# A change to a kernel

A Trainium2 kernel in raw Bass. Each change is traced through the code before it is run; then its result is given, and at the end why.

## The inputs

From the reference program:

~~~python
D_MODEL = 1024
BATCH = 1
SEQ = 1024
DEPTH = 2
GRID_W = 64
HEAD_DIM = 64
N_BRANCH = 4
BRANCH_W = 256
Q_BLOCK = 128
ROPE_THETA = 10000.0
EPS = 1e-6
NEG_INF = -1e30
MLA_HEADS = 4
MLA_Q_LORA = 256
MLA_KV_LORA = 128
MLA_NOPE = 64
MLA_ROPE = 32
MLA_V = 64
GQA_HEADS = 4
GQA_KV_HEADS = 2
DIL_PATTERNS = ((128, 1), (512, 4), (2048, 16))
DIL_GROUPS = 3
DIL_HEADS = 4
WIN_HEADS = 4
WIN_KV_HEADS = 2
WIN_HALF = 128
WIN_BLOCK = 128
T5_BUCKETS = 32
T5_MAX_DIST = 1024
T5_HEADS = DIL_GROUPS * DIL_HEADS + WIN_HEADS
IN_WIDTHS = (
    MLA_Q_LORA, MLA_KV_LORA, MLA_ROPE,
    GQA_HEADS * HEAD_DIM, GQA_KV_HEADS * HEAD_DIM, GQA_KV_HEADS * HEAD_DIM,
    DIL_GROUPS * DIL_HEADS * HEAD_DIM, DIL_GROUPS * DIL_HEADS * HEAD_DIM, DIL_GROUPS * DIL_HEADS * HEAD_DIM,
    WIN_HEADS * HEAD_DIM, WIN_KV_HEADS * HEAD_DIM, WIN_KV_HEADS * HEAD_DIM,
    N_BRANCH * BRANCH_W,
    N_BRANCH * D_MODEL,
)
IN_WIDTH = sum(IN_WIDTHS)
_drawn_inputs = setup_inputs
def setup_inputs(seed: int = 0) -> dict:
    key = jax.random.key(seed)
    ks = jax.random.split(key, 16)
    f32 = jnp.float32
    def nrm(k, shape, scale):
        return jax.random.normal(k, shape, f32) * scale
    def gain(k, shape):
        return 1.0 + 0.05 * jax.random.normal(k, shape, f32)
    return {
        "x": nrm(ks[0], (BATCH, SEQ, D_MODEL), 1.0),
        "norm_g": gain(ks[1], (DEPTH, D_MODEL)),
        "w_in": nrm(ks[2], (DEPTH, D_MODEL, IN_WIDTH), D_MODEL ** -0.5),
        "mla_q_norm_g": gain(ks[3], (DEPTH, MLA_Q_LORA)),
        "mla_kv_norm_g": gain(ks[4], (DEPTH, MLA_KV_LORA)),
        "w_mla_q_up": nrm(ks[5], (DEPTH, MLA_Q_LORA, MLA_HEADS * (MLA_NOPE + MLA_ROPE)), MLA_Q_LORA ** -0.5),
        "w_mla_kv_up": nrm(ks[6], (DEPTH, MLA_KV_LORA, MLA_HEADS * (MLA_NOPE + MLA_V)), MLA_KV_LORA ** -0.5),
        "gqa_q_norm_g": gain(ks[7], (DEPTH, HEAD_DIM)),
        "gqa_k_norm_g": gain(ks[8], (DEPTH, HEAD_DIM)),
        "win_sink": nrm(ks[9], (DEPTH, WIN_HEADS), 0.5),
        "t5_table": nrm(ks[10], (T5_BUCKETS, T5_HEADS), 0.2),
        "w_branch": nrm(ks[11], (DEPTH, N_BRANCH, BRANCH_W, D_MODEL), BRANCH_W ** -0.5),
        "w_out": nrm(ks[12], (DEPTH, D_MODEL, D_MODEL), D_MODEL ** -0.5),
        "final_norm_g": gain(ks[13], (D_MODEL,)),
    }
def setup_inputs(seed=0):
    import zlib
    import numpy as np
    out = dict(_drawn_inputs(seed))
    spreads = {}
    factors = {'norm_g': 6.371,
     'mla_q_norm_g': 8.0,
     'mla_kv_norm_g': 8.0,
     'gqa_q_norm_g': 8.0,
     'gqa_k_norm_g': 8.0,
     'win_sink': 8.0,
     't5_table': 4.069}
    for name, (base, spread) in spreads.items():
        noise = np.random.default_rng([zlib.crc32(name.encode()), seed]).standard_normal(out[name].shape)
        drawn = base * np.exp(spread * noise) if base else spread * noise
        out[name] = jnp.asarray(drawn.astype(out[name].dtype))
    for name, factor in factors.items():
        out[name] = (out[name] * factor).astype(out[name].dtype)
    return out
~~~

## The kernel

This version passes the check below. Parts that the changes do not touch are left out, as marked.

~~~python
from contextlib import ExitStack
import numpy as np
import concourse.bass as bass
from concourse import mybir
F32 = mybir.dt.float32
F32R = mybir.dt.float32r
ALU = mybir.AluOpType
ACT = mybir.ActivationFunctionType
AX = mybir.AxisListType
P = 128
S = 1024
D = 1024
DEPTH = 2
ST = S // P
KC = D // P
HALF = 512
NB = 4
BW = 256
BC = BW // P
HD = 64
HEADS = 4
EPS = 1e-6
# ... lines 23 to 25 left out
A_Q, A_KV, A_KR = 256, 128, 32
A_W = A_Q + A_KV + A_KR
# ... lines 28 to 58 left out
    for kind, ((half, dilation), stride) in enumerate(zip(PATTERNS + ((WIN, 1),), STRIDES + (1,))):
# ... lines 60 to 85 left out
    def settle(self):
        self.eng.wait_ge(self.sem, self.n)
def build(nc, x, norm_g, w_in, q_norm_g, kv_norm_g, w_q_up, w_kv_up, gqa_q_g, gqa_k_g, win_sink,
          t5_table, w_branch, w_out, final_g, c_onehot, c_mask, c_rope_a, c_rope_b, c_ident,
          out):
    with ExitStack() as ctx:
        def sb(name, shape, dt=F32):
            return ctx.enter_context(nc.sbuf_tensor(name, shape, dt))
# ... lines 94 to 103 left out
        xh = sb("xh", [P, KC, S], F32R)
        xl = sb("xl", [P, KC, S], F32R)
# ... lines 106 to 108 left out
        acc_m = acc[:, :].rearrange("p (k s) -> p k s", k=KC)
        ak_high, ak_rest = (acc_split[:, o:o + 4 * S].rearrange("p (h s) -> p h s", h=HEADS) for o in (0, 4 * S))
        rows_split = lent("rows_split", [P, 12 * P])
# ... lines 112 to 114 left out
        dil_late = lent("dil_late", [P, 4 * GROUPS * HEADS * REC], F32)
        maskrow = lent("maskrow", [HEADS, 4, TOEP], F32)
        yh = sb("yh", [P, BC, S], F32R)
        toep_rows = lent("toep_rows", [HEADS, 4, TOEP], F32)
        yl = sb("yl", [P, BC, S], F32R)
# ... lines 120 to 126 left out
        gs_split = lent("gs_split", [P, BC, S])
        gs = sb("gs", [P, BC, S])
# ... lines 129 to 133 left out
        araw = att[:, 4096 - ST * A_W:].rearrange("p (t c) -> p t c", t=ST)
# ... lines 135 to 139 left out
        pt_split = lent("pt_split", [P, 2 * HALF])
# ... lines 141 to 146 left out
        bk_stack = sb("bk_stack", [P, 2, 2, S], F32R)
# ... lines 148 to 158 left out
        A_RING = 4
# ... lines 160 to 170 left out
        halfpow = sb("halfpow", [P, 64])
        stat = sb("stat", [P, 64])
        var = sb("var", [P, 64])
        rstd = sb("rstd", [P, 64])
        cst = sb("cst", [P, 4, 2, REC])
        U_MAX = 32
        mx = sb("mx", [P, U_MAX])
        nm = sb("nm", [P, U_MAX])
        ssum = sb("ssum", [P, U_MAX])
# ... lines 180 to 187 stand in the diff
        prob_flat = prob[:, :, :].rearrange("p b n -> p (b n)")
        pt_flat = ptsb[:, :, :].rearrange("p b n -> p (b n)")
        onehot = gs[0:T5_BUCKETS, :, :].rearrange("b c s -> b (c s)").rearrange("b (k o) -> b k o", k=4)
# ... lines 191 to 209 left out
        pair_out = pt_flat[:, 0:4 * P].rearrange("p (b n) -> p b n", b=2)
        xg = att[:, 0:2 * S].rearrange("p (b k t) -> p b k t", b=2, k=KC)
# ... lines 212 to 217 stand in the diff
        consts_in = sem("consts_in")
        ident_in = sem("ident_in")
# ... lines 220 to 238 left out
        var_set = each_layer("var_set")
        rstd_set = each_layer("rstd_set")
# ... lines 241 to 243 left out
        xh_set = each_layer("xh_set")
        xl_set = each_layer("xl_set")
# ... lines 246 to 251 left out
        silu_done = each_layer("silu_done")
        t_ready = each_layer("t_ready")
        t_freed_dve = each_layer("t_freed_dve")
# ... lines 255 to 257 left out
        cq_set = each_layer("cq_set")
# ... lines 259 to 265 left out
        lg_ready = each_layer("lg_ready")
# ... lines 267 to 275 left out
        yn_set = each_layer("yn_set")
# ... lines 277 to 280 left out
        yh_set = each_layer("yh_set")
        yl_set = each_layer("yl_set")
        mg_ready = each_layer("mg_ready")
        sig_set = each_layer("sig_set")
        mg_done = each_layer("mg_done")
        gates_done = each_layer("gates_done")
        gates_ahead = each_layer("gates_ahead")
# ... lines 288 to 290 left out
        dve_chain = sem("dve_chain")
# ... lines 292 to 299 left out
        tiles = []
# ... lines 301 to 303 left out
        tgroups = []
# ... lines 305 to 309 left out
        def wait_tbank(eng, g, l):
            if g >= 2:
                who, n = tgroups[g - 2]
                eng.wait_ge((t_freed_dve if who == "dve" else t_freed_act)[l], n)
        units = []
# ... lines 315 to 334 left out
        branches = []
        for n in range(NB):
# ... lines 337 to 365 left out
            elif n == 2:
                for g, r in enumerate(STRIDES):
                    L = S // r
# ... lines 369 to 446 left out
        def plan_units(u0, u1, y_by_tile, passes=()):
# ... lines 448 to 550 left out
        def freed(l, f):
            signal, count = fill_freed_at[f]
            return signal[l], count
# ... lines 554 to 558 left out
        def inc(ins, signal, n=1):
            ins.then_inc(signal, n)
# ... lines 561 to 680 left out
                    for t in p["tiles"]:
# ... lines 682 to 714 left out
        def _(pe):
# ... lines 716 to 721 left out
            for l in range(DEPTH):
# ... lines 723 to 730 left out
                def by_channel(dst, t, half, ks=range(KC), act=None):
                    toks = slice(half * HALF, (half + 1) * HALF)
                    ah, al = act or (xh, xl)
# ... lines 734 to 737 left out
                def window_tokens(w, r):
                    c, k0, m = w
                    lo = c + r * k0
                    return vT[:, lo:lo + r * (m - 1) + 1:r]
                def wait_fill(f):
                    if fill_bank[f] in fill_bank[:f]:
                        before = f - 1 - fill_bank[:f][::-1].index(fill_bank[f])
                        pe.wait_ge(*freed(l, before))
# ... lines 746 to 748 left out
                def one_product(dst, t, half, m, ks=range(KC), act=None):
                    i, form = divmod(m, 3)
                    k = ks[i]
                    toks = slice(half * HALF, (half + 1) * HALF)
                    w = (wh, wh, wl)[form][:, t % 2, k, :]
                    ah, al = act or (xh, xl)
# ... lines 755 to 766 left out
                def value_transposes(p, v):
                    g, idx, rows = p["v_groups"][v]
                    if v == 0:
                        pe.wait_ge(*freed(l, p["fill"] + (5 if "g" in p else 7)))
# ... lines 771 to 776 left out
                def wait_operands(p):
                    if "g" not in p:
                        pe.wait_ge(t_freed_act[l], tgroups[p["v_groups"][-1][0]][1])
                    pe.wait_ge(*freed(l, p["fill"] + (3 if "g" in p else 5)))
                    pe.wait_ge(stack_twice[l], 4 * fill_copy[p["fill"] + 1][2])
                    if p is branches[2]["passes"][0]:
                        pe.wait_ge(*freed(l, p["fill"] + 5))
                def merge_part(m0, m1):
                    mms = 3 * WSLOT
                    for m in range(m0, m1):
                        h, i = divmod(m, mms)
                        t = branches[2]["merge_tiles"][h // 2]
                        count = 4 * KC + h
                        if i == 0:
                            pe.wait_ge(w_split[l], t + 1)
                            if h:
                                pe.wait_ge(sig_set[l], count)
                        if i == FILL_MMS and h:
                            pe.wait_ge(mg_done[l], count)
                        if i < FILL_MMS:
                            one_product(ps[:, 2, :], t, h % 2, i)
                        else:
                            ins = one_product(ps[:, 3, :], t, h % 2, i - FILL_MMS, range(KC, WSLOT), (yh, yl))
                            if i == mms - 1:
                                inc(ins, mg_ready[l])
                def tok_step(t, kk, st, bank, w):
# ... lines 803 to 809 stand in the diff
                        pe.matmul(dst, ah, bl, start=False, stop=False, skip_group_check=True)
                        ins = pe.matmul(dst, al, bh, start=False, stop=last, skip_group_check=True)
                    return ins
                def tok_product(tt, w, enter, ready, banks=range(ST), ahead=0, kks_ahead=2):
# ... lines 814 to 831 left out
                def tok_ahead(st):
                    if l:
                        pe.wait_ge(out_added[l - 1], ST + 4 + st + 1)
                    pe.wait_ge(xl_set[l], st + 1)
                    for kk in range(2):
                        pe.wait_ge(w_split[l], tok_a[kk] + 1)
# ... lines 838 to 871 left out
                def values(s, u0):
# ... lines 873 to 878 left out
                    for g, chunks in u["groups"]:
                        who, count = tgroups[g]
                        pe.wait_ge(t_freed_dve[l] if who == "dve" else t_freed_act[l], count)
# ... lines 882 to 899 left out
                def dense_attention(b):
                    u0, u1 = b["span"]
                    y = iter(b["y"])
                    for s, begun, paired, tiles_of in dense_steps(b):
                        for st in tiles_of(s - 6):
# ... lines 905 to 910 stand in the diff
                        if paired(s - 4):
                            pair = (s - 4) // 2
                            pe.wait_ge(pair_emptied[l], pair + 1)
                            for e, v in enumerate(pair_units(pair)):
# ... lines 915 to 918 left out
                        if paired(s - 3):
# ... lines 920 to 922 left out
                            pe.wait_ge(t_freed_dve[l], tgroups[u["groups"][-1][0]][1])
# ... lines 924 to 946 left out
                def enter_a(kk, st):
                    if kk == 0:
                        pe.wait_ge(xl_set[l], st + 1)
                tok_product(tok_a, A_W, enter_a, tok_ready[l], A_BANKS, AHEAD)
                merged = 0
                for b in branches:
# ... lines 953 to 958 left out
                    for i, t in enumerate(b["gate_tiles"] if n == 1 else []):
                        pe.wait_ge(w_split[l], t + 1)
                        for half in range(2):
                            pe.wait_ge(mg_done[l], merged - 3 + 2 * i + half)
                            fill(f + 2 * i + half, t, half)
                    if n == 3:
                        def dilated_y(half):
                            pe.wait_ge(yn_set[l], half + 1)
                            for st in range(half * 4, half * 4 + 4):
                                y_transposes(branches[2]["y"][st], yc[:, half, st % 4, :])
                        for j, t in enumerate(p["tiles"]):
# ... lines 970 to 978 left out
                    for j, t in enumerate(p["tiles"]):
# ... lines 980 to 982 left out
                        for half in range(2):
                            if n == 2 and j < 2:
                                pe.wait_ge(mg_done[l], merged - 3 + 2 * j + half)
                            fill(f + 2 * j + half, t, half)
                    if n == 3:
                        for i, t in enumerate(b["gate_tiles"]):
                            pe.wait_ge(w_split[l], t + 1)
                            for half in range(2):
                                fill(b["gate_fill"] + 2 * i + half, t, half)
# ... lines 992 to 998 stand in the diff
                            fills_part(b["gate_fill"], b["gate_tiles"], PREP_PART * s, PREP_PART * (s + 1))
                            if s < ST:
                                g = b["prep"]["cq", s]
                                pe.wait_ge(cq_set[l], s + 1)
# ... lines 1003 to 1007 left out
                            if 0 <= s - 1 < ST:
                                i = s - 1
                                pe.wait_ge(t_freed_dve[l], tgroups[b["prep"]["cq", i]][1])
# ... lines 1011 to 1030 left out
                    if n < 2:
                        if n == 0:
# ... lines 1033 to 1039 stand in the diff
                            pe.wait_ge(yl_set[l], 2 * 3)
                    if n < 2:
                        dense_attention(b)
                    y = iter(b["y"])
                    ring = units[u0]["ring"]
                    lt, lv, ly = lags(u0)
                    keys_tile = branches[3]["passes"][0]["tiles"][:1]
                    if n >= 2:
                        for s in range(u0, u1 + ly):
                            k, i = divmod(s - u0, 16)
                            if s < u1:
                                if n == 2 and k and i == 0:
                                    wait_operands(b["passes"][k])
# ... lines 1053 to 1058 stand in the diff
                                values(s - lv, u0)
                            if u0 <= s - lt < u1:
# ... lines 1061 to 1068 left out
                                    fills_part(b["gate_fill"], b["gate_tiles"] + keys_tile, GATE_PART * i, GATE_PART * (i + 1))
                            if n == 2 and s >= u1:
                                m = GATE_PART * 16 + TAIL_PART * (s - u1)
                                fills_part(b["gate_fill"], b["gate_tiles"] + keys_tile, m, m + TAIL_PART)
# ... lines 1073 to 1087 left out
                    if n == 3:
                        pe.wait_ge(mg_done[l], merged)
                    pe.wait_ge(exp_done[l], b["passes"][-1]["units"][1])
                    last_y = b["y"][-1]
                    pe.wait_ge(t_freed_dve[l], tgroups[last_y][1])
# ... lines 1093 to 1097 left out
                    for i, t in enumerate(b["merge_tiles"]):
                        pe.wait_ge(w_split[l], t + 1)
                        for half in range(2):
                            if merged % 16 >= 4:
                                pe.wait_ge(mg_done[l], merged - 3)
# ... lines 1103 to 1106 left out
                            if i == 0:
                                pe.wait_ge(yl_set[l], 2 * n + half + 1)
                            if merged % 16 >= 2:
                                pe.wait_ge(mg_done[l], merged - 1)
# ... lines 1111 to 1121 left out
                def enter_out(kk, st):
                    if kk == 0 and st not in (4, 5):
                        pe.wait_ge(mg_done[l], merged + (st - 3 if st < 4 else st - 7))
                    if st == 0:
                        pe.wait_ge(xl_set[l], ST + 2 * kk + 2)
                tok_product(out_tiles[:4], HALF, enter_out, out_ready[l])
                for st in range(ST):
                    bank = 4 + st % 4
                    pe.wait_ge(out_added[l], bank + 1 if st < 4 else ST + st - 3)
                    toks = slice(st * P, (st + 1) * P)
                    for kk in range(4):
# ... lines 1133 to 1139 stand in the diff
                            ins = pe.matmul(ps[:, bank, :], al, bh, start=False, stop=kk == 3 and k == 1)
                    inc(ins, out_ready[l])
# ... lines 1142 to 1144 left out
        def _(act):
# ... lines 1146 to 1162 left out
            chain = Chain(act, act_chain)
            rows_normed(0)
            for l in range(DEPTH):
# ... lines 1166 to 1208 left out
                def empty_fill(p, j, n):
# ... lines 1210 to 1213 left out
                    bank = ps[:, fill_bank[f], :]
# ... lines 1215 to 1218 left out
                    for e in range(2):
                        own = slice(e * HD, (e + 1) * HD)
                        high = stack_at(p, kind, j, e)[0]
                        inc(act.activation(place(high[own, :]), seen(bank[own, :]), ACT.Copy,
                                           scale=-SCALE if kind == "q" else 1.0), stack_high[l])
                def empty_values(p, v, n):
                    g, idx, rows = p["v_groups"][v]
# ... lines 1226 to 1233 stand in the diff
                def silu_sigmoid(b, j):
                    f = b["gate_fill"] + j
                    c, half = divmod(j, 2)
                    if b["n"] == 3:
                        act.wait_ge(yl_set[l], 2 * 2 + half + 1)
                    act.wait_ge(fill_ready[l], f + 1)
                    inc(act.activation(gs[:, c, half * HALF:(half + 1) * HALF], ps[:, fill_bank[f], :],
# ... lines 1241 to 1250 stand in the diff
                for b in branches:
                    n = b["n"]
                    if n in (1, 2):
                        act.wait_ge(mg_done[l], merged)
                    if n == 1:
                        for j in range(2 * BC):
                            silu_sigmoid(b, j)
                    p = b["passes"][0]
                    if n == 2:
                        for j in range(2 * len(p["tiles"])):
                            empty_fill(p, j, n)
                    if n == 3:
                        split_high(2)
                        for j in (6, 7):
                            empty_fill(p, j, n)
                        for j in range(2):
# ... lines 1267 to 1271 left out
                    if n == 0:
                        for s in range(1, ST + 4):
# ... lines 1274 to 1289 left out
                            if 0 <= s - 3 < ST:
# ... lines 1291 to 1294 left out
                                toks = slice(i * P, (i + 1) * P)
# ... lines 1296 to 1303 left out
                    lt, lv, ly = lags(u0)
                    if n < 2:
# ... lines 1306 to 1310 left out
                        for s, begun, paired, _ in dense_steps(b):
# ... lines 1312 to 1315 left out
                            if paired(s - 3):
                                pair = (s - 3) // 2
                                act.wait_ge(pair_ready[l], pair + 1)
                                if pair >= 2:
                                    act.wait_ge(pv_done[l], 2 * pair - 2)
# ... lines 1321 to 1349 left out
                                for j in range(2 * len(after["tiles"])):
                                    if i == emptied_in(j):
                                        empty_fill(after, j, n)
                    if n == 2:
                        act.wait_ge(lg_ready[l], u1)
                        for j in range(2):
                            empty_fill(branches[3]["passes"][0], j, 3)
                        for half in range(2):
                            act.wait_ge(dil_diff[l], half + 1)
                            inc(act.activation(d_exp, d_arg, ACT.Exp), dil_exp[l])
                            act.wait_ge(yn_set[l], 1)
                            for j in range(2 + 2 * half, 4 + 2 * half):
                                empty_fill(branches[3]["passes"][0], j, 3)
# ... lines 1363 to 1381 stand in the diff
                            for g, high in zip(branches[1]["prep"][st], (bq_stack, bk_stack[:, :, 0, :])):
                                act.wait_ge(t_ready[l], g + 1)
                                c = high.shape[1]
# ... lines 1385 to 1391 stand in the diff
        def _(dve):
            dve.memset(halfpow[:, :], -0.5).then_inc(halfpow_set, 1)
            dve.wait_ge(consts_in, 16 * 3)
            dve.tensor_scalar(table, table, -1.0, None, ALU.mult).then_inc(table_negated, 1)
            dve.wait_ge(toep_made, 4)
            dve.tensor_tensor(toep_rows[:, :, :], ps[0:HEADS, 0:4, :], maskrow[:, :, :], ALU.add).then_inc(toep_masked, 1)
            dve.wait_ge(ident_in, 16)
            dve.tensor_tensor(fold[:, :], ident[:, 0:HD], ident[:, HD:2 * HD], ALU.add).then_inc(fold_set, 1)
            def row_gains(m, st):
# ... lines 1401 to 1403 left out
                if st >= 2:
                    dve.wait_ge(xh_set[m], st - 1)
                    dve.wait_ge(xl_set[m], st - 1)
# ... lines 1407 to 1413 left out
            def row_rests(m, st):
                toks = slice(st * P, (st + 1) * P)
                dve.wait_ge(xh_set[m], st + 1)
# ... lines 1417 to 1426 left out
            chain = Chain(dve, dve_chain)
# ... lines 1428 to 1434 left out
            for l in range(DEPTH):
                def step(ins):
                    chain.add(ins)
                    chain.settle()
# ... lines 1439 to 1450 stand in the diff
                    if u["who"] == "act":
# ... lines 1452 to 1460 left out
                    if s - u["ring"] >= u0:
                        dve.wait_ge(t_ready[l], units[s - u["ring"]]["groups"][-1][0] + 1)
# ... lines 1463 to 1493 left out
                    inc(dve.tensor_scalar(yn[:, u["st"] % 2, h * HD:(h + 1) * HD], u["o"],
                                          rs[:, s % U_MAX:s % U_MAX + 1], None, ALU.mult), o_freed_dve[l])
                def gated(g, st):
                    toks = slice(st * P, (st + 1) * P)
# ... lines 1498 to 1501 left out
                for st in range(ST):
                    dve.wait_ge(tok_freed[l], st + 1)
                    if st >= 1:
                        chain.settle()
                    chain.add(dve.tensor_tensor_reduce(
                        prob_flat[:, 0:A_Q], araw[:, st, 0:A_Q], araw[:, st, 0:A_Q], 1.0 / A_Q, 0.0, ALU.mult, ALU.add,
                        stat[:, 2 * st:2 * st + 1]))
# ... lines 1509 to 1516 stand in the diff
                    dve.wait_ge(silu_set[l], b["n"] * 2 * BC + j + 1)
                    inc(dve.tensor_tensor(gs[:, c, toks], ps[:, fill_bank[b["gate_fill"] + j], :], gs[:, c, toks],
                                          ALU.mult), silu_done[l])
                def stack_rests(p, f):
# ... lines 1521 to 1524 left out
                    _, count, _ = fill_copy[f]
                    place, seen = fill_tokens(p, half)
                    bank = ps[:, fill_bank[f], :]
                    base = STACKS_B + 2 * (count - 1)
                    for e in range(2):
                        own, other = slice(e * HD, (e + 1) * HD), slice((1 - e) * HD, (2 - e) * HD)
                        high, rest = stack_at(p, kind, j, e)
                        dve.wait_ge(stack_high[l], base + e + 1)
                        if kind == "q":
                            ins = dve.scalar_tensor_tensor(place(rest[other, :]), seen(bank[own, :]), -SCALE,
                                                           place(high[own, :].bitcast(F32)), ALU.mult, ALU.subtract)
                            continue
                        ins = dve.tensor_tensor(place(rest[own, :]), seen(bank[own, :]),
                                                place(high[own, :].bitcast(F32)), ALU.subtract)
# ... lines 1539 to 1549 stand in the diff
                        step(dve.tensor_tensor(sg, ps[:, bank, :], sg, ALU.mult))
                        inc(dve.tensor_tensor(dst, dst, sg, ALU.add), mg_done[l])
                merged = 0
                for b in branches:
                    n = b["n"]
                    if n in (1, 3):
# ... lines 1556 to 1567 stand in the diff
                            if s < ST:
                                g = b["prep"]["cq", s]
# ... lines 1570 to 1607 left out
                            if 0 <= s - 3 < ST:
                                i = s - 3
                                g = b["prep"]["k", i]
                                toks = slice(i * P, (i + 1) * P)
                                dve.wait_ge(ak_set[l], i + 1)
# ... lines 1613 to 1618 stand in the diff
                    y = iter(b["y"])
                    lt, lv, ly = lags(u0)
                    def rest_part(x, part):
                        g = units[x]["groups"][part][0]
                        dve.wait_ge(pt_high[l], 2 * x + part + 1)
                        slot, some = x % SLOTS, slice(4 * part, 4 * part + 4)
                        inc(dve.tensor_tensor(pt_slots[:, slot, 1, some, :],
# ... lines 1626 to 1631 stand in the diff
                            maxima(s, u0)
                        if paired(s - 5):
# ... lines 1634 to 1641 left out
                    if n >= 2:
                        for s in range(u0, u1 + ly):
# ... lines 1644 to 1649 left out
                            if u0 <= s - lt < u1:
                                for g, chunks in units[s - lt]["groups"]:
                                    if tgroups[g][0] == "dve":
# ... lines 1653 to 1656 left out
                                        while i < len(chunks):
# ... lines 1658 to 1660 left out
                                            ins = dve.tensor_copy(ptsb[0:m, pg % 2, i * P:k * P],
                                                                  ps[0:m, 4 + g % 2, i * P:k * P])
# ... lines 1663 to 1668 stand in the diff
                                h = (s - u0) // 2 - 1
                                merge_product(4 * KC + h, h, 3, sig_mid[:, h % 2, :])
# ... lines 1671 to 1673 left out
                                for j in range(2 * len(after["tiles"])):
# ... lines 1675 to 1680 left out
                    if n == 2:
# ... lines 1682 to 1684 left out
                        for half in range(2):
# ... lines 1686 to 1692 left out
                            for g in range(GROUPS):
                                ins = dve.tensor_tensor(d_arg4[:, g], d_min, field(g, HD), ALU.subtract)
# ... lines 1695 to 1715 left out
                                    stack_rests(windowed, f)
                            for st in range(half * 4, half * 4 + 4):
# ... lines 1718 to 1728 stand in the diff
                    if n == 0:
                        for st in range(ST):
# ... lines 1731 to 1733 left out
                    for i in range(2 * KC):
                        c, half = divmod(i, 2)
                        if n == 0 and half == 0 and c < 4:
# ... lines 1737 to 1740 left out
                            for st in (2 * c, 2 * c + 1):
                                step(dve.tensor_tensor(b_cos, b_rows[st], b_rows[st], ALU.mult))
                                step(dve.tensor_reduce(stat[:, 6 * st:6 * st + 6],
# ... lines 1744 to 1750 stand in the diff
                                    return a.rearrange("p (h c) -> p h c", h=6)
                                def part(a, x1):
# ... lines 1753 to 1772 left out
                                    dve.wait_ge(t_ready[l], branches[1]["prep"][st - 1][1] + 1)
                                over = [P, 6, 2, HD]
# ... lines 1775 to 1782 stand in the diff
                            st = i - KC
                            gq, gk = branches[1]["prep"][st]
                            toks = slice(st * P, (st + 1) * P)
                            dve.wait_ge(stack_high[l], 2 * st + 1)
                            rest = bq_stack[HD:, :, toks]
                            inc(dve.tensor_tensor(rest, ps[HD:, 4 + gq % 2, :].rearrange("p (c t) -> p c t", c=HEADS),
                                                  rest.bitcast(F32), ALU.subtract), t_freed_dve[l])
                            dve.wait_ge(stack_high[l], 2 * st + 2)
# ... lines 1791 to 1797 stand in the diff
                    dve.wait_ge(x_in[st], 16 * (l + 2))
                    dve.wait_ge(out_ready[l], st + 1)
                    inc(dve.tensor_tensor(dst, ps[:, st, :], dst, ALU.add), out_added[l])
# ... lines 1801 to 1814 left out
        def _(pool):
# ... lines 1816 to 1819 left out
            for l in range(DEPTH):
                highs = 2 if l else 0
                ahead_tiles = branches[1]["merge_tiles"][:2] + branches[3]["merge_tiles"][:1]
                def split_ahead(t):
# ... lines 1824 to 1826 left out
                    raw, high, rest = (a[:, t % 2, :, 0:w] for a in (wraw2, wh2, wl2))
# ... lines 1828 to 1830 left out
                def split(t):
                    nonlocal highs
                    source, parts, branch, kk = tiles[t]
                    w = sum(p[1] for p in parts)
                    pool.wait_ge(raw_in[t % 2], 16 * loads_by(t, l))
                    late = t in out_tiles[4:]
# ... lines 1837 to 1841 left out
                    elif t - 2 in ahead_tiles:
                        pool.wait_ge(gates_ahead[l], 2 * ahead_tiles.index(t - 2) + 2)
                        parts = [tuple(a[:, t % 2, k, 0:w] for a in (wraw, wh, wl))
                                 for k in (slice(0, KC), slice(KC, WSLOT))]
# ... lines 1846 to 1853 stand in the diff
                            pool.wait_ge(gates_done[l], 1)
# ... lines 1855 to 1859 left out
                        ins = pool.tensor_tensor(rest, raw, high.bitcast(F32), ALU.subtract)
                    inc(ins, w_split[l])
                def power(i, lo, hi):
                    pool.wait_ge(var_set[l], i + 1)
                    inc(pool.tensor_tensor(rstd[:, lo:hi], var[:, lo:hi], halfpow[:, lo:hi], ALU.pow), rstd_set[l])
                twices = 0
                def keys_twice(p):
                    nonlocal twices
                    pool.wait_ge(w_split[l], splits)
                    for f in range(p["fill"], p["fill"] + 2):
                        pool.wait_ge(*freed(l, f))
# ... lines 1871 to 1877 left out
                twice_after = {p["tiles"][0] + (2 if "g" in p else 3): p for b in branches[2:] for p in b["passes"]}
                def queries(pair):
                    st, h = pair // HEADS * 2, pair % HEADS
                    ring = aq_ring[pair % A_RING]
                    src = aqT[0:QA, h, st * P:(st + 2) * P]
                    pool.wait_ge(t_freed_act[l], tgroups[branches[0]["prep"]["q", st + 1]][1])
                    if pair == A_RING // 2:
                        pool.wait_ge(up_ready[l], ST)
                    if pair >= A_RING:
                        pool.wait_ge(lg_ready[l], 2 * (pair - A_RING) + 2)
                    inc(pool.tensor_copy(ring[0:QA, 0, :], src), aq_high[l])
                    pool.wait_ge(aq_high[l], pair + 1)
                    inc(pool.tensor_tensor(ring[0:QA, 1, :], src, ring[0:QA, 0, :].bitcast(F32), ALU.subtract), aq_set[l])
                tok_b = branches[1]["tok_tiles"]
                for t in range(len(tiles)):
# ... lines 1893 to 1904 left out
                    if t == tok_b[1]:
                        for pair in range(A_RING, 2 * ST):
                            queries(pair)
                    splits = t + 1
# ... lines 1909 to 1917 stand in the diff
                for st in range(ST):
# ... lines 1919 to 1934 left out
~~~

## The check

Each version is built for the chip and then run in the instruction-level simulator with its race detector on. The run must end, and the outputs must be finite and agree with the reference within bounds. A version can fail by a data race, a semaphore race, a deadlock, NaN or inf, wrong values, a read of memory that it has not written, or a refusal by the build. The simulator fills memory that was never written with NaN and refuses most reads of bytes that still belong to an earlier tile.

## Change 1, to the kernel above

~~~diff
--- before.py
+++ after.py
@@ -180,8 +180,11 @@
         rs = sb("rs", [P, U_MAX])
         vT = prob[:, 1, :]
         late_w = [[a.rearrange("p (k c) -> p k c", k=2) for a in pair]
-                  for pair in [(bk_stack[:, i, 0, :], bk_stack[:, i, 1, :]) for i in range(2)] +
+                  for pair in [(gs_split[:, 0, :], gs_split[:, 1, :]), (pt_split[:, :], rows_split[:, 0:S])] +
                   [(y[:, 0, :], y[:, 1, :]) for y in (yh, yl)]]
+        merged_parts = [(bk_stack[:, k, 0, :], bk_stack[:, k, 1, :]) if k < 2 else (xh[:, k, :], xl[:, k, :])
+                        for k in range(KC)]
+        x_parts = [(xh[:, k, :], xl[:, k, :]) for k in range(KC)]
         wraw2 = wraw[:, :, 0:KC, :].rearrange("p b (k x) c -> p b k (x c)", k=2)
         wh2 = wh[:, :, 0:KC, :].rearrange("p b (k x) c -> p b k (x c)", k=2)
         wl2 = wl[:, :, 0:KC, :].rearrange("p b (k x) c -> p b k (x c)", k=2)
@@ -212,6 +215,7 @@
         sig = gs[:, :, :].rearrange("p c s -> p (c s)").rearrange("p (b n) -> p b n", b=4)
         fin_g = att[:, 0:D]
         squares = att[:, 2 * S:4 * S].rearrange("p (b n) -> p b n", b=2)
+        warm = sb("warm", [P, 1])
         ps = ctx.enter_context(nc.psum_tensor("ps", [P, 8, HALF], F32))
         def each_layer(name, n=DEPTH):
             return [sem(f"{name}_{i}") for i in range(n)]
@@ -803,7 +807,7 @@
                     toks = slice(st * P, (st + 1) * P)
                     dst = ps[:, bank, 0:w]
                     for k in range(2):
-                        ah, al = xh[:, 2 * kk + k, toks], xl[:, 2 * kk + k, toks]
+                        ah, al = (a[:, toks] for a in (merged_parts if tiles[t][0] == "out" else x_parts)[2 * kk + k])
                         bh, bl = wh2[:, t % 2, k, 0:w], wl2[:, t % 2, k, 0:w]
                         first, last = kk == 0 and k == 0, kk == 3 and k == 1
                         pe.matmul(dst, ah, bh, start=first, stop=False, skip_group_check=True)
@@ -905,6 +909,8 @@
                             pe.wait_ge(o_freed_dve[l], units[s - 6]["o_count"])
                             y_transposes(next(y), yn[:, st % 2, :])
                         if begun(s):
+                            if s == u0 + 1:
+                                pe.wait_ge(*freed(l, b["gate_fill"] + 3))
                             if s - 2 >= u0:
                                 pe.wait_ge(exp_done[l], s - 1)
                             logits(s)
@@ -992,7 +998,7 @@
                             if i == 0:
                                 for v in range(len(p["v_groups"])):
                                     value_transposes(p, v)
-                        pe.wait_ge(silu_done[l], 4 * 2 * BC)
+                        pe.wait_ge(*freed(l, b["gate_fill"] + 1))
                     if n == 0:
                         pe.wait_ge(upw_in, 32 * (l + 1))
                         for s in range(ST + 3):
@@ -1033,7 +1039,7 @@
                             pe.wait_ge(t_freed_dve[l], tgroups[b["prep"]["k", ST - 1]][1])
                         else:
                             pe.wait_ge(t_freed_dve[l], tgroups[b["prep"][ST - 1][1]][1])
-                        pe.wait_ge(*freed(l, p["fill_end"] - 1))
+                        pe.wait_ge(*freed(l, b["gate_fill"] + 1))
                     else:
                         wait_operands(p)
                         if n == 3:
@@ -1053,6 +1059,8 @@
                                 if s - 2 >= u0:
                                     pe.wait_ge(nm_set[l], s - 1)
                                 logits(s)
+                            if n == 3 and s - lv == u0:
+                                pe.wait_ge(*freed(l, b["gate_fill"] + 3))
                             if u0 <= s - lv < u1:
                                 if n == 2 and (s - lv - u0) % 16 == 0:
                                     pe.wait_ge(t_freed_act[l], tgroups[b["passes"][(s - lv - u0) // 16]["v_groups"][-1][0]][1])
@@ -1133,7 +1141,7 @@
                         if st == 0:
                             pe.wait_ge(w_split[l], out_tiles[4 + kk] + 1)
                         for k in range(2):
-                            ah, al = xh[:, 2 * kk + k, toks], xl[:, 2 * kk + k, toks]
+                            ah, al = (a[:, toks] for a in merged_parts[2 * kk + k])
                             bh, bl = late_w[kk][0][:, k, :], late_w[kk][1][:, k, :]
                             pe.matmul(ps[:, bank, :], ah, bh, start=kk == 0 and k == 0, stop=False)
                             pe.matmul(ps[:, bank, :], ah, bl, start=False, stop=False)
@@ -1226,8 +1234,11 @@
                     dst = cv[p["hp"]] if n == 2 else bv
                     empty_group(g, dst[0:rows, idx[0]:idx[0] + len(idx), :],
                                 ps[0:rows, 4 + g % 2, 0:len(idx) * P].rearrange("p (t c) -> p t c", c=P))
-                def merge_gate(count, bank, dst, ring):
-                    act.wait_ge(mg_ready[l], count + 1)
+                def merge_gate(count, bank, dst, ring, ahead=0):
+                    if ahead:
+                        act.wait_ge(gates_ahead[l], ahead)
+                    else:
+                        act.wait_ge(mg_ready[l], count + 1)
                     if count % 16 >= ring:
                         act.wait_ge(mg_done[l], count + 1 - ring)
                     inc(act.activation(dst, ps[:, bank, :], ACT.Sigmoid), sig_set[l])
@@ -1241,10 +1252,10 @@
                                        ACT.Sigmoid), silu_set[l])
                 def merged_high(k):
                     act.wait_ge(mg_done[l], 6 * KC + 2 * k + 2)
-                    inc(act.activation(xh[:, k, :], acc_m[:, k, :], ACT.Copy), xh_set[l])
-                def split_high(n):
-                    act.wait_ge(t_freed_dve[l], tgroups[branches[n]["y"][-1]][1])
-                    for half in range(2):
+                    inc(act.activation(merged_parts[k][0], acc_m[:, k, :], ACT.Copy), xh_set[l])
+                def split_high(n, halves=range(2)):
+                    for half in halves:
+                        act.wait_ge(t_freed_dve[l], tgroups[branches[n]["y"][4 * half + 3]][1])
                         toks = slice(half * HALF, (half + 1) * HALF)
                         inc(act.activation(yh[:, :, toks], gs[:, :, toks], ACT.Copy), yh_set[l])
                 merged = 0
@@ -1363,19 +1374,22 @@
                     if n == 2:
                         merged += 2 * KC
                         continue
-                    split_high(n)
+                    split_high(n, (0,))
+                    if n:
+                        act.activation(warm[:, :], halfpow[:, 0:1], ACT.Sigmoid)
+                    split_high(n, (1,))
                     if n == 0:
                         for st in range(ST):
                             act.wait_ge(tok_ready[l], ST + st + 1)
                             act.activation(b_rows[st], ps[:, st, 0:BW + P], ACT.Copy)
                             inc(act.activation(vb[st][:, :, 0:HD], ps[:, st, BW + P:].rearrange("p (h c) -> p h c", h=2),
                                                ACT.Copy), tok_freed[l])
-                    act.wait_ge(yl_set[l], 2 * (n + 1))
                     for i in range(2 * KC):
-                        if merged == 8 * KC - 1:
-                            act.wait_ge(gates_done[l], 1)
-                            merged_high(0)
-                        merge_gate(merged, merged % 4, sig[:, merged % 4, :], 4)
+                        if i < 2:
+                            act.wait_ge(yl_set[l], 2 * n + i + 1)
+                        if n == 3 and i in (4, 6):
+                            merged_high(i // 2 - 2)
+                        merge_gate(merged, merged % 4, sig[:, merged % 4, :], 4, (0, i + 1, 0, i + 5)[n] if i < (0, 4, 0, 2)[n] else 0)
                         merged += 1
                         if n == 0 and i >= KC:
                             st = i - KC
@@ -1385,7 +1399,8 @@
                                 inc(act.activation(high[:, :, st * P:(st + 1) * P],
                                                    ps[:, 4 + g % 2, 0:c * P].rearrange("p (c t) -> p c t", c=c),
                                                    ACT.Copy), stack_high[l])
-                for k in range(1, KC):
+                act.wait_ge(gates_done[l], 1)
+                for k in range(2, KC):
                     merged_high(k)
                 rows_normed(l + 1)
         @block.vector
@@ -1439,12 +1454,15 @@
                 chain.add(dve.tensor_scalar(gqg[:, 0, :], gqg[:, 0, :], -SCALE, None, ALU.mult))
                 chain.add(dve.tensor_scalar(nsink[:, :], sink[:, :], -1.0, None, ALU.mult))
                 pg = 0
-                powers = 0
-                def rsqrt_mean(n):
-                    nonlocal powers
-                    inc(dve.tensor_scalar(var[:, 0:n], stat[:, 0:n], 1.0, EPS, ALU.mult, ALU.add), var_set[l])
-                    powers += 1
-                    dve.wait_ge(rstd_set[l], powers)
+                def mean_set(lo, hi):
+                    inc(dve.tensor_scalar(var[:, lo:hi], stat[:, lo:hi], 1.0, EPS, ALU.mult, ALU.add), var_set[l])
+                def scale_latents(s):
+                    if s % 4 == 0:
+                        dve.wait_ge(rstd_set[l], s // 4 + 1)
+                    dve.tensor_scalar(araw[:, s, 0:A_Q], araw[:, s, 0:A_Q], rstd[:, 2 * s:2 * s + 1],
+                                      None, ALU.mult)
+                    inc(dve.tensor_scalar(araw[:, s, A_Q:A_Q + A_KV], araw[:, s, A_Q:A_Q + A_KV],
+                                          rstd[:, 2 * s + 1:2 * s + 2], None, ALU.mult), cq_set[l])
                 def maxima(s, u0):
                     u = units[s]
                     dve.wait_ge(lg_ready[l], s + 1)
@@ -1509,8 +1527,11 @@
                     chain.add(dve.tensor_tensor_reduce(
                         prob_flat[:, A_Q:A_Q + A_KV], araw[:, st, A_Q:A_Q + A_KV], araw[:, st, A_Q:A_Q + A_KV], 1.0 / A_KV, 0.0,
                         ALU.mult, ALU.add, stat[:, 2 * st + 1:2 * st + 2]))
-                chain.settle()
-                rsqrt_mean(2 * ST)
+                    if st % 4 == 3:
+                        chain.settle()
+                        mean_set(2 * st - 6, 2 * st + 2)
+                    if st == 5:
+                        scale_latents(0)
                 def silu(b, j):
                     c, half = divmod(j, 2)
                     toks = slice(half * HALF, (half + 1) * HALF)
@@ -1539,11 +1560,13 @@
                     inc(ins, stack_rest[l])
                 def merged_rest(k):
                     dve.wait_ge(xh_set[l], ST + k + 1)
-                    inc(dve.tensor_tensor(xl[:, k, :], acc_m[:, k, :], xh[:, k, :].bitcast(F32), ALU.subtract), xl_set[l])
+                    high, rest = merged_parts[k]
+                    inc(dve.tensor_tensor(rest, acc_m[:, k, :], high.bitcast(F32), ALU.subtract), xl_set[l])
                 def merge_product(count, i, bank, sg):
                     c, half = divmod(i, 2)
                     dst = acc_m[:, c, half * HALF:(half + 1) * HALF]
                     dve.wait_ge(sig_set[l], count + 1)
+                    dve.wait_ge(mg_ready[l], count + 1)
                     if count < 2 * KC:
                         inc(dve.tensor_tensor(dst, ps[:, bank, :], sg, ALU.mult), mg_done[l])
                     else:
@@ -1556,12 +1579,6 @@
                         for j in range(2 * BC):
                             silu(b, j)
                     if n == 0:
-                        def scale_latents(s):
-                            dve.tensor_scalar(araw[:, s, 0:A_Q], araw[:, s, 0:A_Q], rstd[:, 2 * s:2 * s + 1],
-                                              None, ALU.mult)
-                            inc(dve.tensor_scalar(araw[:, s, A_Q:A_Q + A_KV], araw[:, s, A_Q:A_Q + A_KV],
-                                                  rstd[:, 2 * s + 1:2 * s + 2], None, ALU.mult), cq_set[l])
-                        scale_latents(0)
                         for s in range(ST + 4):
                             if s + 1 < ST:
                                 scale_latents(s + 1)
@@ -1613,6 +1630,11 @@
                                 inc(dve.tensor_tensor(ak_rest[0:QA, :, toks],
                                                       ps[0:QA, 4 + g % 2, :].rearrange("p (h t) -> p h t", h=HEADS),
                                                       ak_high[0:QA, :, toks].bitcast(F32), ALU.subtract), t_freed_dve[l])
+                    def y_rests(n, half):
+                        toks = slice(half * HALF, (half + 1) * HALF)
+                        dve.wait_ge(yh_set[l], 2 * n + half + 1)
+                        inc(dve.tensor_tensor(yl[:, :, toks], gs[:, :, toks], yh[:, :, toks].bitcast(F32),
+                                              ALU.subtract), yl_set[l])
                     u0, u1 = b["span"]
                     if n == 3:
                         dve.wait_ge(bias_in[3], 16 * HEADS * (l + 1))
@@ -1626,6 +1648,8 @@
                                               ps[:, 4 + g % 2, :].rearrange("p (j t) -> p j t", t=P),
                                               pt_slots[:, slot, 0, some, :].bitcast(F32), ALU.subtract), t_freed_dve[l])
                     for s, begun, paired, tiles_of in dense_steps(b) if n < 2 else []:
+                        if s == u1 + 5:
+                            y_rests(n, 0)
                         for st in tiles_of(s - 6):
                             gated(next(y), st)
                         if begun(s):
@@ -1663,6 +1687,8 @@
                                             i = k
                                         inc(ins, t_freed_dve[l])
                                     pg += 1
+                            if n == 3 and s == u1 + ly - 1:
+                                y_rests(n, 0)
                             if n != 2 and u0 <= s - ly < u1 and units[s - ly]["head"] == HEADS - 1:
                                 gated(next(y), units[s - ly]["st"])
                             if n == 3 and s > u0 and (s - u0) % 2 == 0 and s - u0 <= 4 * KC:
@@ -1718,11 +1744,9 @@
                                 gated(b["y"][st], st)
                         for f in range(windowed["fill"] + 4, windowed["fill"] + 6):
                             stack_rests(windowed, f)
-                    for half in range(2):
-                        toks = slice(half * HALF, (half + 1) * HALF)
-                        dve.wait_ge(yh_set[l], 2 * n + half + 1)
-                        inc(dve.tensor_tensor(yl[:, :, toks], gs[:, :, toks], yh[:, :, toks].bitcast(F32),
-                                              ALU.subtract), yl_set[l])
+                    if n == 2:
+                        y_rests(n, 0)
+                    y_rests(n, 1)
                     if n == 2:
                         merged += 2 * KC
                         continue
@@ -1744,7 +1768,8 @@
                                                        b_cos.rearrange("p (h c) -> p h c", h=6), AX.X, ALU.add))
                         if n == 0 and half == 0 and c == 3:
                             step(dve.tensor_scalar(stat[:, 0:6 * ST], stat[:, 0:6 * ST], 1.0 / HD, None, ALU.mult))
-                            rsqrt_mean(6 * ST)
+                            mean_set(0, 6 * ST)
+                            dve.wait_ge(rstd_set[l], 3)
                         if n == 0 and c >= 4:
                             for st in (2 * (c - 4) + half,):
                                 def heads(a):
@@ -1775,8 +1800,8 @@
                                 inc(dve.tensor_tensor(b_out, heads(b_cos).unsqueeze(2).to_broadcast(over),
                                                       heads(b_sin).unsqueeze(2).to_broadcast(over), ALU.add), rope_set[l])
                                 dve.wait_ge(rope_set[l], ST + st + 1)
-                        if merged == 8 * KC - 1:
-                            merged_rest(0)
+                        if n == 3 and i in (5, 7):
+                            merged_rest(i // 2 - 2)
                         merge_product(merged, i, 6 + merged % 2, sig[:, merged % 4, :])
                         merged += 1
                         if n == 0 and c >= 4:
@@ -1791,7 +1816,7 @@
                             inc(dve.tensor_tensor(bk_stack[:, :, 1, toks],
                                                   ps[:, 4 + gk % 2, 0:2 * P].rearrange("p (c t) -> p c t", c=2),
                                                   bk_stack[:, :, 0, toks].bitcast(F32), ALU.subtract), t_freed_dve[l])
-                for k in range(1, KC):
+                for k in range(2, KC):
                     merged_rest(k)
                 for st in range(ST):
                     dst = acc_x[:, st, 0:HALF]
@@ -1846,8 +1871,8 @@
                     else:
                         parts = [tuple(a[:, t % 2, 0:WSLOT if branch is not None else KC, 0:w] for a in (wraw, wh, wl))]
                     for part, (raw, high, rest) in enumerate(parts):
-                        if late and i < 2:
-                            pool.wait_ge(lg_ready[l], len(units))
+                        if late and i == 0:
+                            pool.wait_ge(mg_done[l], 8 * KC)
                         elif late:
                             pool.wait_ge(mg_ready[l], 8 * KC)
                         elif t == out_tiles[1]:
@@ -1909,9 +1934,10 @@
                     if t in twice_after:
                         keys_twice(twice_after[t])
                     if t == branches[0]["gate_tiles"][0]:
-                        power(0, 0, 2 * ST)
+                        power(0, 0, ST)
+                        power(1, ST, 2 * ST)
                     if t == branches[0]["merge_tiles"][4]:
-                        power(1, 0, 6 * ST)
+                        power(2, 0, 6 * ST)
                 if l + 1 < DEPTH:
                     for t in range(2):
                         split_ahead(t)
~~~

### Trace

1. Hunks in order, no judgement.
- Buffers: `late_w[0]` moves from `bk_stack` to `gs_split`, `late_w[1]` to `pt_split` and `rows_split`. New lists `merged_parts` (k<2 in `bk_stack`, the rest in `xh`/`xl`) and `x_parts`; new `warm`.
- PE: `tok_step` and the late output product read these lists. Waits become `freed(gate_fill + 1)`, with `freed(gate_fill + 3)` later.
- ACT: `merge_gate` may wait on `gates_ahead`; `split_high` goes by half; `yl_set` is waited per half; `merged_high(0)` and `(1)` come inside branch 3's merge.
- DVE: the variance is set in halves, `scale_latents(0)` comes at st 5, `y_rests` goes by half, `merge_product` waits `mg_ready`, `merged_rest` moves.
- Pool: the first late tile waits `mg_done` 64; there are three powers.

2. Shapes. `gs_split[:, 0, :]` is [128, 1024], `pt_split` [128, 1024], `rows_split[:, 0:S]` 1024 of 1536. Each rearranges with k=2 to 512 columns, matching `late_w[kk][0][:, k, :]`. `bk_stack[:, k, 0, :]` is [128, 1024] F32R, as is `xh[:, k, :]`. The dtype default in `lent` is left out; its F32 uses name F32 explicitly. `warm` is 4 bytes per partition before padding, and the total cannot be formed.

3. Can pool overwrite live data in the new late buffers? The first late tile executes `pool.wait_ge(mg_done[l], 8 * KC)`, i.e. 64 = 4 branches × 16, so every merge in the layer is done. The second late tile waits `mg_ready` 64, later on the same queue. Does this deadlock? The 64 merges need only weight tiles up to branch 3's merge tiles. The old waits already had late tiles 2 and 3 at `mg_ready` 64, so those tiles precede them in pool's order. No late tile feeds `mg_done`, so no cycle closes.

4. Merged activations. Branch 3 starts at `merged` = 48. ACT at i=4 runs `merged_high(0)`, waiting `mg_done` 6*8+2 = 50. DVE reaches 50 after i=0,1, whose sigmoids ACT has already issued. DVE at i=5 waits `xh_set` ST+1, from ACT's i=4. ACT at i=6 waits 52 (DVE i=2,3); DVE at i=7 waits ST+2. For k=2..7 ACT first waits `gates_done`, because those rows overwrite `xh`. Increment order is still k=0..7, so `xl_set` at `ST + 2 * kk + 2` covers both parts of each tile.

5. Does `bk_stack` still hold keys at `merged_high(0)`? `mg_done` 50 follows `mg_ready` 50 through `dve.wait_ge(mg_ready[l], count + 1)`. PE issues that merge after all branch 3 logits, and the Trainium skill's tensor engine page states that matmuls complete in program order. The keys are dead.

6. Reading side. `tok_step` picks `merged_parts` when `tiles[t][0] == "out"`; the late product always uses it. The first field of a tile is unpacked as `source`; the lines that fill it are left out, so the string match cannot be checked.

7. Per-half splitting. `sig` is `gs` as four 512-column blocks: 0 and 2 are first halves, 1 and 3 second halves. Could a sigmoid overwrite outputs that `y_rests` still reads? At i=0 ACT waits `yl_set` 2n+1 and writes block 0; at i=1 it waits 2n+2 and writes block 1. Blocks 2 and 3 come later. `y_rests(n, 0)` reads blocks 0 and 2, and `y_rests(n, 1)` blocks 1 and 3, so all reads are covered. ACT's own copies are covered by the same waits, since `y_rests` waits for `yh_set`, which they increment.

8. Does the earlier `y_rests(n, 0)` deadlock? For n<2 DVE waits `yh_set` 2n+1 at s = u1+5. ACT gets there after its own dense steps, whose paired work ends near s-3 < u1, fed by DVE's s-5 work before u1+5. ACT's half-0 copy waits only for output tile 3, gated far earlier. For n=3 the point is s = u1+ly-1. ACT's last mid-merge sigmoid, h=15, needs `mg_ready` 48, for which PE waits `mg_done` 47, i.e. DVE's h=14 at s-u0 = 30. That is earlier, and the wait closes.

9. Does branch 3's half-0 write to `yh` hit branch 2's merge still reading it? Output tile 3 alone would not order it. In `merge_part` the count on `mg_ready` comes on the last product using `(yh, yl)`, and `merge_gate` for h=15 waits for 48. That call sits among omitted ACT lines; DVE consumes h=15 at s-u0 = 32, in the unit loop, so the printed structure puts the call before `split_high(3, ...)`. DVE's `yl` write waits on `yh_set`, so it inherits the order.

10. Early gates. For n=1, i<4 waits `gates_ahead` 1..4; for n=3, i<2 waits 5, 6. Pool's `2 * ahead_tiles.index(t - 2) + 2` (2, 4, 6) agrees with one count per half. The sigmoid no longer implies that the product is ready; the added `mg_ready` wait in `merge_product` restores that before bank `6 + merged % 2` is read. Gates use banks 0..3, so ACT and PE are on different banks.

11. Variance. DVE increments `var_set` at st 3 and st 7, each after `chain.settle()`. Pool's powers wait 1, 2, 3. DVE waits `rstd_set` 1 at st 5, 2 at s=4, 3 for the rotary rows. Could pool be unable to reach the first power? It follows the first gate tile's split, needing earlier token tiles consumed; those products do not wait for scaled latents. The third `mean_set` overwrites `var` after DVE has waited for both earlier powers. In-place scaling of row 0 at st 5 follows later settles covering its reductions.

12. `cq_set` 1 now implies only `tok_freed` 6. Could the first transposes, in banks 4 and 5, hit unread token rows 6 or 7? `A_BANKS` is left out. `tok_ahead(st)` waits `out_added` ST+4+st+1, which frees bank 4+st, suggesting that rows 0 and 1 sit in banks 4 and 5. They are free by count 6, as far as the lines show.

13. PE bank waits. In the dense branches the first logits wait for gate fills 0 and 1, and the second, at `s == u0 + 1`, for fills 2 and 3. In branch 3 the second pair is awaited before the first values. `fill_bank` is left out, so the bank map cannot be checked. Each later wait is on DVE work already required by the old wait, so no deadlock is added.

14. `warm` is written by ACT alone and never read. `halfpow` was written once at the start; pool's power and the `rstd_set` wait precede any branch 1 work on ACT.

15. Weighing. No fault is established. The riskiest new access is ACT's sigmoid into `gs` while the second half is still being split; `act.wait_ge(yl_set[l], 2 * n + i + 1)` closes it. Residual risk lies in the unseen bank map for the relaxed gate-fill waits, where a data race would be the likeliest failure. The forecast is that the version passes.

Verdict before the run: it passes the check (chance of passing: 75 in 100).

### Result

The version failed with a data race.

~~~text
RaceCondition: Single-core race (core 0)
WRITE(yh) without proper synchronization with prior op READ(dil_late) which is DVE instruction #975, but this WRITE is only synchronized with DVE instructions through #974.
Prior Instruction I-22805 : DVE TensorTensor wait:S[dil_exp_0]>=2 out=[dt.float32@ptsb_set+32:[[1024, 128], [1, 16]]] in=[dt.float32@ptsb_set+80:[[1024, 128], [1, 16]], dt.float32@dil_late_set+65:[[3168, 128], [66, 16]]] op=AluOpType.mult  update:S[dve_chain]++1
Current Instruction I-18738 : ACT Activation wait:S[t_freed_dve_0]>=276 out=[dt.float32r@yh_set:[[2048, 128], [1024, 2], [1, 512]]] in=[dt.float32@gs_set:[[2048, 128], [1024, 2], [1, 512]], 0, 1, 0] func=ActivationFunctionType.Copy  update:S[yh_set_0]++1
~~~

## Why change 1 failed

Another version passed the same check. Against the failing version:

~~~diff
--- before.py
+++ after.py
@@ -1271,6 +1271,7 @@
                         for j in range(2 * len(p["tiles"])):
                             empty_fill(p, j, n)
                     if n == 3:
+                        act.wait_ge(yn_set[l], 2)
                         split_high(2)
                         for j in (6, 7):
                             empty_fill(p, j, n)
~~~

The write into `yh` comes from `split_high(2)`. Its half-0 output starts `yh` at no offset. `dil_late` is `lent` and declared ahead of `yh = sb(...)` with only the equally lent `maskrow` between them, and the message treats a write to `yh` as conflicting with a read of `dil_late`, so they share bytes.

The old `split_high` waited once, for `branches[n]["y"][-1]`, the last output tile, before either copy. The change waits for `branches[n]["y"][4 * half + 3]`, so half 0 needs only tile 3: `t_freed_dve_0>=276`. On DVE, branch 2 runs `for half in range(2):`, gating tiles `half * 4` to `half * 4 + 3` each time. Half 1 still combines after that: #975 waits `dil_exp_0>=2` and multiplies 16 values per partition out of `dil_late`. ACT's order reaches only #974.

Hunk 1 adds `act.wait_ge(yn_set[l], 2)`. PE takes `yn_set` `half + 1` as its licence to transpose that half, so 2 means both combinations are complete. This is a cure, although the incrementing line is left out.

A chip could be harmed: the Trainium skill's overview says engines run in parallel and synchronize only through semaphores, so the copy can replace records DVE still needs. The deciding rule, that a wait on half a producer frees only what that half finished with, follows from code and message.

The trace in hindsight. No step visited `split_high(2)`. Step 7 tested the per-half waits only against `sig` over `gs` ("so all reads are covered"); step 8 treated n<2 and n=3; step 9 asked only whether branch 3's copy overwrites `yh` during branch 2's merge. All assumed `yh` had no tenant but itself. Step 2 met `lent` and noticed only its dtype default.

The printed clues were `dil_late = lent("dil_late", [P, 4 * GROUPS * HEADS * REC], F32)` two lines above `yh = sb("yh", ...)`, and the DVE loop `for half in range(2):` that gates four tiles before the second half. Asking what else the removed wait on `["y"][-1]` covered would have led to `dil_late`, though the body of `lent` is left out. Step 15 then named the `sig` write as riskiest, and placed the residual race in the bank map, the wrong place.

To carry over. When one wait for a last tile is split into a wait per half, list every tenant of the memory written, lent buffers included, and check that the earlier half's wait follows each tenant's last read.
